# A change to a kernel

A Trainium2 kernel in Tile for eight cores. Each change is traced through the code before it is run; then its result is given, and at the end why.

## The inputs

From the reference program:

~~~python
D_MODEL = 1024
BATCH = 1
SEQ = 512
DEPTH = 1
D_MIX = D_MODEL
D_ATT = D_MIX // 2
D_HYENA = D_MIX - D_ATT
DIFF_HEAD_DIM = 64
V_HEAD_DIM = 2 * DIFF_HEAD_DIM
N_DIFF_HEADS = D_ATT // V_HEAD_DIM
N_HYENA_GROUPS = 8
HYENA_GROUP_DIM = D_HYENA // N_HYENA_GROUPS
D_IN = 3 * D_ATT + 3 * D_HYENA
HYENA_SHORT_CONV = 3
HYENA_EMB_DIM = 33
HYENA_FILTER_ORDER = 64
HYENA_DECAY_TARGET = 1e-2
HYENA_FAST_DECAY = 0.3
HYENA_SLOW_DECAY = 1.5
D_FF = 2816
REL_BUCKETS = 32
REL_MAX_DIST = 128
Q_BLOCK = 128
RMS_EPS = 1e-6
kernel_name = "hymba_diffattn_hyena_macaron_encoder"
F32 = jnp.float32
_drawn_inputs = setup_float32
def setup_float32(seed: int = 0) -> dict:
    key = jax.random.key(0)
    ks = iter(jax.random.split(key, 48))
    def nrm(shape, scale):
        return jax.random.normal(next(ks), shape, F32) * scale
    def gain(shape):
        return 1.0 + nrm(shape, 0.02)
    D, L, FO, E = D_MODEL, DEPTH, HYENA_FILTER_ORDER, HYENA_EMB_DIM
    return {
        "x": nrm((BATCH, SEQ, D), 1.0),
        "rel_bias": nrm((REL_BUCKETS, N_DIFF_HEADS), 0.2),
        "ffn1_norm": gain((L, D)),
        "ffn1_w_gate": nrm((L, D, D_FF), D ** -0.5),
        "ffn1_w_up": nrm((L, D, D_FF), D ** -0.5),
        "ffn1_w_down": nrm((L, D_FF, D), D_FF ** -0.5),
        "mix_norm": gain((L, D)),
        "w_in": nrm((L, D, D_IN), D ** -0.5),
        "lambda_q1": nrm((L, DIFF_HEAD_DIM), 0.1),
        "lambda_k1": nrm((L, DIFF_HEAD_DIM), 0.1),
        "lambda_q2": nrm((L, DIFF_HEAD_DIM), 0.1),
        "lambda_k2": nrm((L, DIFF_HEAD_DIM), 0.1),
        "diff_subln": gain((L, V_HEAD_DIM)),
        "hy_conv_w": nrm((L, HYENA_SHORT_CONV, 3 * D_HYENA), HYENA_SHORT_CONV ** -0.5),
        "hy_conv_b": nrm((L, 3 * D_HYENA), 0.02),
        "hy_f_w1": nrm((L, E, FO), E ** -0.5),
        "hy_f_b1": nrm((L, FO), 0.02),
        "hy_f_w2": nrm((L, FO, FO), FO ** -0.5),
        "hy_f_b2": nrm((L, FO), 0.02),
        "hy_f_w3": nrm((L, FO, FO), FO ** -0.5),
        "hy_f_b3": nrm((L, FO), 0.02),
        "hy_f_w4": nrm((L, FO, 2 * D_HYENA), FO ** -0.5),
        "hy_f_freq": gain((L, FO)),
        "hy_bias": nrm((L, D_HYENA), 1.0),
        "hy_out_norm": gain((L, D_HYENA)),
        "w_out": nrm((L, D_MIX, D), D_MIX ** -0.5),
        "ffn2_norm": gain((L, D)),
        "ffn2_w_gate": nrm((L, D, D_FF), D ** -0.5),
        "ffn2_w_up": nrm((L, D, D_FF), D ** -0.5),
        "ffn2_w_down": nrm((L, D_FF, D), D_FF ** -0.5),
        "final_norm": gain((D,)),
    }
def setup_float32(seed=0):
    import zlib
    import numpy as np
    out = dict(_drawn_inputs(seed))
    spreads = {}
    factors = {'ffn1_norm': 4.617,
     'lambda_k1': 8.0,
     'lambda_q2': 8.0,
     'diff_subln': 7.276,
     'hy_conv_b': 2.856,
     'hy_f_b1': 3.487,
     'hy_f_b2': 3.319,
     'hy_f_b3': 2.706,
     'hy_f_freq': 5.004,
     'hy_out_norm': 5.692,
     'ffn2_norm': 8.0,
     'final_norm': 2.777}
    for name, (base, spread) in spreads.items():
        noise = np.random.default_rng([zlib.crc32(name.encode()), seed]).standard_normal(out[name].shape)
        drawn = base * np.exp(spread * noise) if base else spread * noise
        out[name] = __import__('jax').numpy.asarray(drawn.astype(out[name].dtype))
    for name, factor in factors.items():
        out[name] = (out[name] * factor).astype(out[name].dtype)
    return out
def setup_inputs():
    return {k: jnp.asarray(v).astype(jnp.bfloat16) for k, v in setup_float32(0).items()}
~~~

## The kernel

This version passes the check below. Parts that the changes do not touch are left out, as marked.

~~~python
import math
import ml_dtypes
import numpy as np
import concourse.bass as bass
from concourse import mybir
from concourse.kernels.custom_comms import mesh
BF = mybir.dt.bfloat16
F32 = mybir.dt.float32
ACT = mybir.ActivationFunctionType
OP = mybir.AluOpType
AX = mybir.AxisListType
EPS = 1e-6
GROUPS = [list(range(8))]
LN_EXP = "natural_log_exp_and_others"
SILU = "silu_and_others"
def input_shard_spec():
    a = ("core_a", "core_b", "hbm")
    return {
        "ffn1_w_gate": (None, None, a),
        "ffn1_w_up": (None, None, a),
        "ffn1_w_down": (None, a, None),
        "ffn2_w_gate": (None, None, a),
        "ffn2_w_up": (None, None, a),
        "ffn2_w_down": (None, a, None),
        "hy_bias": (None, a),
        "hy_out_norm": (None, a),
    }
def _consts():
    bf = ml_dtypes.bfloat16
    n = np.arange(512)
    ang = 2 * np.pi * np.outer(n + 0.5, n + 0.5) / 1024
    cs = np.stack([np.cos(ang), np.sin(ang)]).astype(bf)
    L = 512
    t = np.linspace(0.0, 1.0, L, dtype=np.float32)[:, None]
    w = (2.0 * math.pi * np.arange(L, dtype=np.float32)[:, None] / L).astype(np.float32)
    f = np.linspace(1e-4, 15, 16, dtype=np.float32)[None, :]
    fw = (f * w).astype(np.float32)
    z = np.concatenate([t, np.cos(fw), -np.sin(fw)], axis=-1).astype(np.float32)
    zhi = z.astype(bf)
    zlo = (z - zhi.astype(np.float32)).astype(bf)
    zt = np.zeros((128, 512), bf)
    zt[0:33] = zhi.T
    zt[64:97] = zlo.T
    rel = np.arange(1024) - 511
    na = np.abs(rel)
    nf = np.maximum(na, 1).astype(np.float32)
    large = 8 + (np.log(nf / 8) / math.log(128 / 8) * 8).astype(np.int32)
    large = np.minimum(large, 15)
    bucket = np.where(rel > 0, 16, 0) + np.where(na < 8, na, large)
    oh = np.zeros((32, 1024), bf)
    oh[bucket, np.arange(1024)] = 1
    half = np.pi * (n + 0.5) / 1024
    cols = np.zeros((128, 12), np.float32)
    cols[:, 0:4] = (np.cos(half) / 512).reshape(4, 128).T
    cols[:, 4:8] = (np.sin(half) / 512).reshape(4, 128).T
    cols[:, 8:12] = -t[:, 0].reshape(4, 128).T
    max_decay = math.log(1e-2) / 0.3
    min_decay = math.log(1e-2) / 1.5
    deltas = np.abs(np.linspace(min_decay, max_decay, 512, dtype=np.float32))[None, :]
    ident = np.eye(128).astype(bf)
    flip = np.eye(128)[::-1].copy().astype(bf)
    return cs, zt, oh, cols, deltas, np.concatenate([ident, flip], axis=1)
I32 = mybir.dt.int32
def kernel(tc, ins, outs):
# ... lines 65 to 67 left out
    zt_d = nc.inline_tensor(zt_np, name="k_zt")
# ... lines 69 to 72 left out
    vec_d = nc.dram_tensor("bias_vec", [4, 1024], BF)
    seg = {"load": None, "insts": []}
    def order(a, b, sync=False):
        cls = mybir.DependencyClass.Sync if sync else mybir.DependencyClass.NoSync
        tc.add_manual_dep(a, b.name, mybir.DependencyInfo(cls, mybir.DependencyReason.DATA), reason="placed by hand")
    def ins_of(i):
        return getattr(i, "ins", i)
    def table(name):
        p = ins_of(nc.scalar.preload_act_table_set(name))
        for i in seg["insts"]:
            order(p, i)
        seg["load"], seg["insts"] = p, []
    def act(**kw):
        i = ins_of(nc.scalar.activation(**kw))
        order(i, seg["load"])
        seg["insts"].append(i)
        return i
    from contextlib import ExitStack
    with ExitStack() as st:
        cp = st.enter_context(tc.sbuf_pool(name="cp", bufs=1))
        wk = st.enter_context(tc.sbuf_pool(name="wk", bufs=2))
        w1p = st.enter_context(tc.sbuf_pool(name="w1p", bufs=1))
        pp = st.enter_context(tc.psum_pool(name="pp", bufs=8))
        TT, TS, STT = nc.vector.tensor_tensor, nc.vector.tensor_scalar, nc.vector.scalar_tensor_tensor
        mm = nc.tensor.matmul
        def ps(dtype=F32, n=512):
            return pp.tile([128, n], dtype, name="ps", tag="ps")
        hot = cp.tile([128, 512], BF, name="hot")
        nc.vector.memset(hot[:], 0.0)
        def warm(n, after=None, width=256):
            pt = ps()
            for _ in range(n):
                i = ins_of(mm(pt[:, 0:width], hot[:, 0:128], hot[:, 0:width], start=True, stop=True))
                if after is not None:
                    order(i, after)
        table(LN_EXP)
        xsrc = ins["x"][0].rearrange("(s h j) d -> h s j d", h=2, j=32)
        x = cp.tile([128, 4, 1024], BF, name="x")
        idn = cp.tile([128, 256], BF, name="idn")
        ident, flip = idn[:, 0:128], idn[:, 128:256]
        g1r = cp.tile([8, 128], BF, name="g1r")
        zt = cp.tile([128, 512], BF, name="zt")
        cols = cp.tile([128, 12], F32, name="cols")
        def load_x(eng, t):
            eng.dma_start(out=x[:, t, :], in_=xsrc[t // 2, 4 * (t % 2):4 * (t % 2) + 4])
        load_x(nc.sync, 0)
        nc.scalar.dma_start(out=idn[:], in_=idn_d[:, :])
        load_x(nc.sync, 1)
        nc.scalar.dma_start(out=g1r[:], in_=ins["ffn1_norm"][0].rearrange("(n p) -> n p", p=128))
        nc.scalar.dma_start(out=zt[:], in_=zt_d[:, :])
        ppid = nc.gpsimd.partition_id()
        va = cp.tile([4, 128], BF, name="va")
        for r, k in enumerate(["hy_f_b1", "hy_f_b2", "hy_f_b3", "hy_f_freq"]):
            nc.gpsimd.dma_start(out=va[r:r + 1, :].rearrange("p (a b) -> p a b", a=2),
                                in_=ins[k][:, :].unsqueeze(1).to_broadcast([1, 2, 64]))
        w1d = cp.tile([128, 2, 64], BF, name="w1d")
        nc.vector.memset(w1d[:], 0.0)
        wds = [w1d] + [cp.tile([128, 2, 64], BF, name=k) for k in ("w2d", "w3d")]
        for t, k, n in zip(wds, ("hy_f_w1", "hy_f_w2", "hy_f_w3"), (33, 64, 64)):
            for r in (0, 64):
                nc.gpsimd.dma_start(out=t[r:r + n], in_=ins[k][0].unsqueeze(1).to_broadcast([n, 2, 64]))
        w4d = cp.tile([128, 2, 64], BF, name="w4d")
        for r in (0, 64):
            nc.gpsimd.dma_start(out=w4d[r:r + 64], in_=ins["hy_f_w4"][0].rearrange("f (s c) -> f s c", s=2)[:, :, bass.ds(ppid * 64, 64)])
        def load_w(key, name):
            w = cp.tile([128, 8, 352], BF, name=name)
            nc.sync.dma_start(out=w[:], in_=ins[key][0].rearrange("(n p) d -> p n d", p=128))
            return w
        def load_d(p):
            wd = cp.tile([128, 3, 1024], BF, name=p + "wd")
            nc.sync.dma_start(out=wd[:, 0:2, :], in_=ins[p + "_w_down"][0, 0:256, :].rearrange("(n p) d -> p n d", p=128))
            nc.sync.dma_start(out=wd[:96, 2, :], in_=ins[p + "_w_down"][0, 256:352, :])
            return wd
        wgu1 = (load_w("ffn1_w_gate", "wg1"), load_w("ffn1_w_up", "wu1"))
        load_x(nc.sync, 2)
        load_x(nc.sync, 3)
# ... lines 149 to 152 left out
        rb = cp.tile([32, 4], BF, name="rb")
        nc.sync.dma_start(out=rb[:], in_=ins["rel_bias"][:, :])
        oh = cp.tile([32, 1024], BF, name="oh")
        nc.sync.dma_start(out=oh[:], in_=oh_d[:, :])
        xo = cp.tile([64, 1024], BF, name="xo")
        dl = cp.tile([128, 64], F32, name="dl")
        hb0 = cp.tile([1, 64], BF, name="hb0")
        vec = cp.tile([64, 128], BF, name="vec")
# ... lines 161 to 177 left out
        wm = cp.tile([128, 8, 576], BF, name="wm")
# ... lines 179 to 186 left out
        cs = cp.tile([128, 2, 4, 512], BF, name="cs")
# ... lines 188 to 191 left out
        eps = cp.tile([128, 1], F32, name="eps")
        nc.vector.memset(eps[:], EPS)
        ones_d = cp.tile([128, 128], BF, name="ones_d")
        nc.vector.memset(ones_d[:], 1.0 / 1024)
        ones_e = cp.tile([128, 128], BF, name="ones_e")
        nc.vector.memset(ones_e[:], 1.0 / 128)
        ones1 = cp.tile([128, 128], BF, name="ones1")
        nc.vector.memset(ones1[:], 1.0)
        bd64 = cp.tile([128, 128], BF, name="bd64")
        nc.vector.memset(bd64[:], 0.0)
        for c in (0, 64):
            nc.vector.memset(bd64[c:c + 64, c:c + 64], 1.0 / 64)
        def rsqrt(out, src, scale=1.0):
            act(out=out, in_=src, func=ACT.Ln, scale=scale, bias=eps[:])
            return act(out=out, in_=out, func=ACT.Exp, scale=-0.5)
        xT = [cp.tile([128, 8, 256], BF, name=f"xT{h}") for h in range(2)]
        def square_sum(t, ssq, on_act):
            junk = wk.tile([128, 1024], BF, name="junk")
            xi = x[:, t, :]
            if on_act:
                return ins_of(nc.scalar.activation(out=junk[:], in_=xi, func=ACT.Square, accum_out=ssq))
            return ins_of(STT(out=junk[:], in0=xi, scalar=1.0, in1=xi, op0=OP.mult, op1=OP.mult, accum_out=ssq))
        def stats(h, after=None):
            out = []
            for i in range(2):
                ssq = wk.tile([128, 1], F32, name="ssq")
# ... lines 218 to 220 left out
                rst = wk.tile([128, 1], F32, name="rst")
                rsqrt(rst[:], ssq[:], 1.0 / 1024)
                dgx = cp.tile([128, 128], BF, name=f"dgx{h}{i}")
# ... lines 224 to 226 left out
        def trans(h, dgx, nwarm):
            for i in range(2):
                for b in range(2):
                    pt = ps()
                    for d in range(4):
                        last = mm(pt[:, d * 128:(d + 1) * 128], x[:, 2 * h + i, (4 * b + d) * 128:(4 * b + d + 1) * 128], dgx[i][:], start=True, stop=True)
                    if i == 1 and b == 1:
                        for d in range(4):
                            evac = nc.scalar.activation(out=xT[h][:, 4 * b + d, i * 128:(i + 1) * 128], in_=pt[:, d * 128:(d + 1) * 128],
                                                 func=ACT.Copy, scale=g1c[:, 4 * b + d:4 * b + d + 1])
                    else:
                        TT(out=xT[h][:, 4 * b:4 * b + 4, i * 128:(i + 1) * 128], in0=pt[:].rearrange("p (d t) -> p d t", d=4),
                           in1=g1c[:, 4 * b:4 * b + 4].unsqueeze(2).to_broadcast([128, 4, 128]), op=OP.mult)
                if nwarm:
                    warm(nwarm, ins_of(last))
            return ins_of(evac)
        MW = (128, 128, 96)
        def gate_up(w, mov, m, h, between=None):
            mw = MW[m]
            pgu = []
            for ww in w:
                pt = ps()
                for k in range(8):
                    mm(pt[:mw, 0:256], ww[:, k, m * 128:m * 128 + mw], mov(k), start=k == 0, stop=k == 7)
                pgu.append(pt)
                if between is not None and len(pgu) == 1:
                    between()
            s = wk.tile([128, 256], BF, name="silu")
            act(out=s[:mw], in_=pgu[0][:mw, 0:256], func=ACT.Silu)
            TT(out=h[:mw, m, :], in0=pgu[1][:mw, 0:256], in1=s[:mw], op=OP.mult)
        def hidden():
            return wk.tile([128, 3, 256], BF, name="hid")
        def down(wd, h, name, stream):
            y = wk.tile([128, 8, 8, 32], BF, name="y")
            r = wk.tile([128, 8, 256], BF, name="yr")
            for b in range(4):
                pt = ps()
                for e in range(2):
                    d = 2 * b + e
                    for m in range(3):
                        last = mm(pt[:, e * 256:(e + 1) * 256], wd[:MW[m], m, d * 128:(d + 1) * 128], h[:MW[m], m, :], start=m == 0, stop=m == 2)
                dst, src = y[:, :, 2 * b:2 * b + 2, :], pt[:].rearrange("p (e s j) -> p s e j", e=2, s=8)
                if b % 2:
                    nc.scalar.copy(out=dst, in_=src)
                else:
                    nc.vector.tensor_copy(out=dst, in_=src)
            mesh.tile_mesh_alltoall_device(tc, r[:], y[:].rearrange("p s d t -> p s (d t)"), replica_groups=GROUPS, stream=stream)
            return r, ins_of(last)
        def reduce_add(r, res, out):
            pt = ps()
            for i in range(8):
                last = mm(pt[:, 0:256], ident, r[:, i, :], start=i == 0, stop=i == 7)
            reduce_add.mm = ins_of(last)
            return ins_of(STT(out=out, in0=pt[:, 0:256].rearrange("p (a b) -> p a b", a=8), scalar=0.5, in1=res, op0=OP.mult, op1=OP.add))
        def norm(xx, gcol, out, nh):
            sq = wk.tile([128, nh, 8, 32], BF, name=f"sq{nh}")
            sqi = ins_of(nc.scalar.activation(out=sq[:], in_=xx, func=ACT.Square))
            if norm.root is not None:
                order(sqi, norm.root)
            pm = ps()
            n = nh * 32
            for d in range(8):
                norm.last = mm(pm[:, 0:n], ones_d[:], sq[:, :, d, :], start=d == 0, stop=d == 7)
            xg = wk.tile([128, nh, 8, 32], F32, name=f"xg{nh}")
            for h in range(nh):
                TT(out=xg[:, h], in0=xx[:, h], in1=gcol.unsqueeze(2).to_broadcast([128, 8, 32]), op=OP.mult)
            rs = wk.tile([128, nh, 32], F32, name=f"rs{nh}")
            norm.root = rsqrt(rs[:].rearrange("p a b -> p (a b)"), pm[:, 0:n])
            for h in range(nh):
                last = TT(out=out[h], in0=xg[:, h], in1=rs[:, h].unsqueeze(1).to_broadcast([128, 8, 32]), op=OP.mult)
            return ins_of(last)
        norm.root = None
        def gather(h, out, stream):
            mesh.tile_mesh_allgather_device(tc, out.rearrange("p r d t -> p r (d t)"), h.rearrange("p d t -> p (d t)"),
                                            "R p f -> S p R f", replica_groups=GROUPS, stream=stream)
        warm(8, width=512)
        pg = ps(BF, 1024)
        nc.tensor.transpose(pg[:, 0:8], g1r[:, :], ident[0:8, 0:8])
        g1c = cp.tile([128, 8], F32, name="g1c")
        nc.vector.tensor_copy(out=g1c[:], in_=pg[:, 0:8])
        dgA = stats(0)
        evacA = trans(0, dgA, 5)
        dgB = stats(1, evacA)
        table(SILU)
        mov1 = [lambda k, h=h: xT[h][:, k, :] for h in range(2)]
        hA, hB = hidden(), hidden()
        MAGIC = 12582912.0
        def mlp(l, cur):
            pt = ps()
            mm(pt[:], wds[l][:].rearrange("p a b -> p (a b)"), cur[:], start=True, stop=True)
            tt = w1p.tile([128, 512], F32, name="tt")
            TS(out=tt[:], in0=pt[:], scalar1=fs[:], scalar2=fb[:, l:l + 1], op0=OP.mult, op1=OP.add)
            kk = w1p.tile([128, 512], F32, name="kk")
            TS(out=kk[:], in0=tt[:], scalar1=MAGIC, scalar2=-MAGIC, op0=OP.add, op1=OP.add)
            TT(out=tt[:], in0=tt[:], in1=kk[:], op=OP.subtract)
            a = w1p.tile([128, 512], F32, name="sina")
            act(out=a[:], in_=tt[:], func=ACT.Sin, scale=6.283185)
            nx = w1p.tile([128, 512], BF, name="nx")
            nc.scalar.copy(out=nx[:], in_=a[:])
            TT(out=nx[64:128], in0=a[64:128], in1=nx[64:128], op=OP.subtract)
            return nx
        mids = []
        gate_up(wgu1, mov1[0], 0, hA)
        gate_up(wgu1, mov1[0], 1, hA)
        pg = ps(BF, 1024)
        nc.tensor.transpose(pg[:, 0:4], va[:, :], ident[0:4, 0:4])
        fv = cp.tile([128, 4], F32, name="fv")
        nc.vector.tensor_copy(out=fv[:], in_=pg[:, 0:4])
        fs = cp.tile([128, 1], F32, name="fs")
        TS(out=fs[:], in0=fv[:, 3:4], scalar1=1.0 / (2 * math.pi), scalar2=None, op0=OP.mult)
        fb = cp.tile([128, 3], F32, name="fb")
        TS(out=fb[:], in0=fv[:, 0:3], scalar1=fs[:], scalar2=None, op0=OP.mult)
        cur = mlp(0, zt)
        gate_up(wgu1, mov1[0], 2, hA)
        trans(1, dgB, 0)
        gate_up(wgu1, mov1[1], 0, hB, between=lambda: mids.append(mlp(1, cur)))
        cur = mids[0]
        rA, _ = down(wd1, hA, "A", "a")
        cur = mlp(2, cur)
        bv = cp.tile([4, 1024], BF, name="bv")
        for i in range(2):
            pt = ps()
            mm(pt[0:4, :], rb[:], oh[:, i * 512:(i + 1) * 512], start=True, stop=True)
            nc.scalar.copy(out=bv[:, i * 512:(i + 1) * 512], in_=pt[0:4, :])
        nc.sync.dma_start(out=vec_d[:, :], in_=bv[:])
        bias = cp.tile([128, 2, 512], BF, name="bias")
        for qt in range(2):
            base = head * 1024 + (511 - 64 * 7 - 32 * qt - 15) - (pid % 2) * 16
            nc.sync.dma_start(out=bias[:, qt, :], in_=bass.AP(vec_d, base, [[64, 8], [1, 16], [1, 512]]))
        gate_up(wgu1, mov1[1], 1, hB)
        xoT = cp.tile([128, 2, 8, 32], F32, name="xoT")
        po = ps(BF, 1024)
        for d in range(8):
            nc.tensor.transpose(po[:, d * 64:(d + 1) * 64], xo[:, d * 128:(d + 1) * 128], ident[0:64, 0:64])
        nc.scalar.copy(out=xoT[:], in_=po[:, 0:512].rearrange("p (d h j) -> p h d j", d=8, h=2))
        pg = ps(BF, 1024)
        nc.tensor.transpose(pg[:, 0:64], vec[:, :], ident[0:64, 0:64])
        vc = cp.tile([128, 64], F32, name="vc")
        nc.vector.tensor_copy(out=vc[:], in_=pg[:, 0:64])
        gmc, g2c, gfc = (vc[:, 8 * i:8 * i + 8] for i in range(3))
        x1 = cp.tile([128, 2, 8, 32], F32, name="x1")
        hm = cp.tile([128, 2, 8, 8, 32], BF, name="agath")
        hs = [cp.tile([128, 8, 32], BF, name=f"hs{h}") for h in range(2)]
        gate_up(wgu1, mov1[1], 2, hB, between=lambda: reduce_add(rA, xoT[:, 0], x1[:, 0]))
        table(LN_EXP)
        ph = ps()
        for i in range(4):
            mm(ph[:, i * 128:(i + 1) * 128], cur[:, i * 128:(i + 1) * 128], w4d[:].rearrange("p a b -> p (a b)"), start=True, stop=True)
        dec = cp.tile([128, 4, 64], F32, name="dec")
        for i in range(4):
            act(out=dec[:, i, :], in_=dl[:], func=ACT.Exp, scale=cols[:, 8 + i:9 + i])
        hd = cp.tile([128, 4, 2, 64], F32, name="hd")
        for s in range(2):
            TT(out=hd[:, :, s, :], in0=ph[:].rearrange("p (i s c) -> p i s c", i=4, s=2)[:, :, s, :], in1=dec[:], op=OP.mult)
        nc.vector.memset(hd[0:1, 0, 1, :], 0.0)
        TT(out=hd[0:1, 0, 0, :], in0=hd[0:1, 0, 0, :], in1=hb0[:], op=OP.add)
        pm_t = cp.tile([128, 4, 2, 64], BF, name="pm_t")
        TT(out=pm_t[:, :, 0, :], in0=hd[:, :, 0, :], in1=hd[:, :, 1, :], op=OP.add)
        TT(out=pm_t[:, :, 1, :], in0=hd[:, :, 0, :], in1=hd[:, :, 1, :], op=OP.subtract)
        rB, lastB = down(wd1, hB, "B", "b")
        norm(x1[:, 0:1], gmc, [hs[0][:]], 1)
        gather(hs[0][:], hm[:, 0], "a")
        fc = [ps(), ps()]
        for s in range(2):
            for f in range(4):
                for t in range(4):
                    kdft = ins_of(mm(fc[s][:, f * 128:(f + 1) * 128], cs[:, s, t, f * 128:(f + 1) * 128],
                                     pm_t[:, t].rearrange("p a b -> p (a b)"), start=t == 0, stop=t == 3))
        x1b = reduce_add(rB, xoT[:, 1], x1[:, 1])
        warm(7, reduce_add.mm)
        after = norm(x1[:, 1:2], gmc, [hs[1][:]], 1)
        gather(hs[1][:], hm[:, 1], "b")
        woa = cp.tile([128, 4, 1024], BF, name="woa")
        woh = cp.tile([128, 4, 1024], BF, name="woh")
        wg2 = cp.tile([128, 8, 352], BF, name="wg2")
        wu2 = cp.tile([128, 8, 352], BF, name="wu2")
        wd2 = cp.tile([128, 3, 1024], BF, name="wd2")
        for o, src in ((woh[:], ins["w_out"][0, 512:1024, :].rearrange("(n p) d -> p n d", p=128)),
                       (woa[:], ins["w_out"][0, 0:512, :].rearrange("(n p) d -> p n d", p=128)),
                       (wg2[:], ins["ffn2_w_gate"][0].rearrange("(n p) d -> p n d", p=128)),
                       (wu2[:], ins["ffn2_w_up"][0].rearrange("(n p) d -> p n d", p=128)),
                       (wd2[:, 0:2], ins["ffn2_w_down"][0, 0:256, :].rearrange("(n p) d -> p n d", p=128)),
                       (wd2[:96, 2, :], ins["ffn2_w_down"][0, 256:352, :])):
            order(ins_of(nc.sync.dma_start(out=o, in_=src)), after, sync=True)
        wgu2 = (wg2, wu2)
        lf = cp.tile([128, 2], F32, name="lf")
        nc.vector.memset(lf[:], 0.0)
        lh = cp.tile([128, 4], BF, name="lh")
        for i in range(2):
            TT(out=lf[0:64, i:i + 1], in0=vc[0:64, 34 + 2 * i:35 + 2 * i], in1=vc[0:64, 35 + 2 * i:36 + 2 * i], op=OP.mult)
        nc.vector.tensor_copy(out=lh[:, 0:2], in_=lf[:])
        TT(out=lh[:, 2:4], in0=lf[:], in1=lh[:, 0:2], op=OP.subtract)
        pl = ps()
        mm(pl[:, 0:2], ones1[:], lh[:, 0:2], start=True, stop=False)
        mm(pl[:, 0:2], ones1[:], lh[:, 2:4], start=False, stop=True)
        ls = cp.tile([128, 2], F32, name="ls")
        act(out=ls[:], in_=pl[:, 0:2], func=ACT.Exp)
        nlam = cp.tile([128, 1], F32, name="nlam")
        TS(out=nlam[:], in0=ls[:, 0:1], scalar1=0.2, scalar2=None, op0=OP.add)
        TT(out=nlam[:], in0=ls[:, 1:2], in1=nlam[:], op=OP.subtract)
        gs = cp.tile([128, 1], F32, name="gs")
        TS(out=gs[:], in0=vc[:, 33:34], scalar1=0.8, scalar2=None, op0=OP.mult)
        dg = cp.tile([128, 3, 128], BF, name="dg")
        for i in range(3):
            TS(out=dg[:, i], in0=ident, scalar1=vc[:, 24 + i:25 + i], scalar2=None, op0=OP.mult)
        dgb = cp.tile([128, 128], BF, name="dgb")
        TS(out=dgb[:], in0=ident, scalar1=vc[:, 27:28], scalar2=None, op0=OP.mult)
        dg0 = cp.tile([64, 3, 64], BF, name="dg0")
        for i in range(3):
            TS(out=dg0[:, i], in0=idn[0:64, 0:64], scalar1=vc[0:64, 28 + i:29 + i], scalar2=None, op0=OP.mult)
        zA = cp.tile([128, 514], BF, name="zA")
        z0 = cp.tile([64, 514], BF, name="z0")
        kT = cp.tile([128, 512], BF, name="kT")
        vT = cp.tile([128, 512], BF, name="vT")
        qT = cp.tile([128, 256], BF, name="qT")
        nc.vector.memset(zA[:], 0.0)
        nc.vector.memset(z0[:], 0.0)
        def proj(lo, w, mv, n=256):
            pt = ps()
            for k in range(8):
                proj.last = ins_of(mm(pt[:w, 0:n], wm[:, k, lo:lo + w], mv(k), start=k == 0, stop=k == 7))
            return pt
        def nat(ap, h):
            return ap.rearrange("p (r h j) -> p h r j", h=2, j=32)[:, h]
        def spread(dst, pt, w, h, on_act):
            dst, src = nat(dst, h), pt[:w, 0:256].rearrange("p (r j) -> p r j", j=32)
            if on_act:
                nc.scalar.copy(out=dst, in_=src)
            else:
                nc.vector.tensor_copy(out=dst, in_=src)
        movm = [lambda k, h=h: hm[:, h, :, k, :] for h in range(2)]
        qhalf = nc.tensor.partition_id() % 2
        def proj_z(h):
            spread(zA[:, 1:513], proj(384, 128, movm[h]), 128, h, True)
        def proj_k(h):
            spread(kT[:], proj(0, 128, movm[h]), 128, h, False)
        def proj_0(h):
            spread(z0[:, 1:513], proj(512, 64, movm[h]), 64, h, True)
        def proj_v(h):
            spread(vT[:], proj(256, 128, movm[h]), 128, h, False)
            return proj.last
        def proj_q(h):
            pq = proj(128, 128, lambda k: hm[:, h, :, k, bass.ds(qhalf * 16, 16)], 128)
            TS(out=qT[:, h * 128:(h + 1) * 128], in0=pq[:, 0:128], scalar1=0.125, scalar2=None, op0=OP.mult)
        sc = [cp.tile([128, 4, 2, 64], F32, name=f"sc{s}") for s in range(2)]
        for s in range(2):
            nc.scalar.copy(out=sc[s][:].rearrange("p a b c -> p (a b c)"), in_=fc[s][:])
        kr = cp.tile([128, 4, 64], F32, name="kr")
        ki = cp.tile([128, 4, 64], F32, name="ki")
        for f in range(4):
            cf, sf = cols[:, f:f + 1], cols[:, 4 + f:5 + f]
            t1 = wk.tile([128, 2, 64], F32, name="t1")
            order(ins_of(TS(out=t1[:, 0], in0=sc[1][:, f, 0], scalar1=sf, scalar2=None, op0=OP.mult)), x1b)
            TS(out=t1[:, 1], in0=sc[1][:, f, 1], scalar1=cf, scalar2=None, op0=OP.mult)
            STT(out=kr[:, f], in0=sc[0][:, f, 0], scalar=cf, in1=t1[:, 0], op0=OP.mult, op1=OP.add)
            STT(out=ki[:, f], in0=sc[0][:, f, 1], scalar=sf, in1=t1[:, 1], op0=OP.mult, op1=OP.subtract)
        proj_z(0)
        proj_q(0)
        proj_k(0)
        proj_0(0)
        last = proj_v(0)
        warm(6, last)
        proj_z(1)
        proj_q(1)
        sm = cp.tile([128, 4], F32, name="sm")
        nm = cp.tile([128, 4], F32, name="nm")
        rc = cp.tile([128, 4], F32, name="rc")
        P = [[cp.tile([128, 512], BF, name=f"P{qt}{c}") for c in range(2)] for qt in range(2)]
        def scores(qt, c):
            pt = ps()
            mm(pt[:], flip, bias[:, qt, :], start=True, stop=False)
            mm(pt[:], qT[c * 64:(c + 1) * 64, qt * 128:(qt + 1) * 128], kT[c * 64:(c + 1) * 64, :], start=False, stop=True)
            return qt, c, pt
        def soft(qt, c, pt):
            j = qt * 2 + c
            nc.vector.tensor_reduce(out=nm[:, j:j + 1], in_=pt[:], axis=AX.X, op=OP.max, negate=True)
            act(out=P[qt][c][:], in_=pt[:], func=ACT.Exp, bias=nm[:, j:j + 1], accum_out=sm[:, j:j + 1])
        aT = cp.tile([128, 4, 256], BF, name="aT")
        def weights(qt):
            c0 = 2 * qt
            nc.vector.reciprocal(out=rc[:, c0:c0 + 2], in_=sm[:, c0:c0 + 2])
            TT(out=rc[:, c0 + 1:c0 + 2], in0=rc[:, c0 + 1:c0 + 2], in1=nlam[:], op=OP.mult)
            dr = wk.tile([128, 2, 128], BF, name="dr")
            nc.scalar.activation(out=dr[:, 0], in_=ident, func=ACT.Copy, scale=rc[:, c0:c0 + 1])
            TS(out=dr[:, 1], in0=ident, scalar1=rc[:, c0 + 1:c0 + 2], scalar2=None, op0=OP.mult)
            pt = ps()
            for kb in range(4):
                for c in range(2):
                    last = mm(pt[:, kb * 128:(kb + 1) * 128], P[qt][c][:, kb * 128:(kb + 1) * 128], dr[:, c], start=c == 0, stop=c == 1)
            weights.mm = ins_of(last)
            (nc.vector.tensor_copy if qt else nc.scalar.copy)(
                out=aT[:].rearrange("p k (s q j) -> p q k s j", s=8, q=2)[:, qt], in_=pt[:].rearrange("p (k s j) -> p k s j", k=4, s=8))
        proj_k(1)
        pu = ps()
        for t in range(4):
            for i in range(3):
                mm(pu[:, t * 128:(t + 1) * 128], zA[:, t * 128 + i:t * 128 + i + 128], dg[:, i], start=i == 0, stop=False)
            mm(pu[:, t * 128:(t + 1) * 128], ones1[:], dgb[:], start=False, stop=True)
        puv = pu[:].rearrange("p (t s c) -> p t s c", t=4, s=2)
        u1 = cp.tile([128, 4, 64], BF, name="u1")
        nc.scalar.copy(out=u1[:], in_=puv[:, :, 0, :])
        vx = cp.tile([128, 4, 64], BF, name="vx")
        TT(out=vx[:], in0=puv[:, :, 1, :], in1=u1[:], op=OP.mult)
        soft(*scores(0, 0))
        soft(*scores(0, 1))
        pU = ps()
        for s in range(2):
            for f in range(4):
                o = (s * 4 + f) * 64
                for t in range(4):
                    mm(pU[:, o:o + 64], cs[:, s, t, f * 128:(f + 1) * 128], vx[:, t, :], start=t == 0, stop=t == 3)
        s10 = scores(1, 0)
        proj_0(1)
        uc, us = pU[:, 0:256], pU[:, 256:512]
        krf, kif = kr[:].rearrange("p a b -> p (a b)"), ki[:].rearrange("p a b -> p (a b)")
        ym = [w1p.tile([128, 256], BF, name=f"ym{i}") for i in range(4)]
        yf = cp.tile([128, 2, 256], BF, name="yf")
        TT(out=ym[0][:], in0=uc, in1=krf, op=OP.mult)
        TT(out=ym[1][:], in0=us, in1=kif, op=OP.mult)
        TT(out=yf[:, 0], in0=ym[0][:], in1=ym[1][:], op=OP.add)
        TT(out=ym[2][:], in0=us, in1=krf, op=OP.mult)
        TT(out=ym[3][:], in0=uc, in1=kif, op=OP.mult)
        TT(out=yf[:, 1], in0=ym[2][:], in1=ym[3][:], op=OP.subtract)
        s11 = scores(1, 1)
        pu0 = ps()
        for b in range(2):
            for i in range(3):
                mm(pu0[64 * b:64 * b + 64, 0:256], dg0[:, i], z0[:, 256 * b + i:256 * b + i + 256], start=i == 0, stop=i == 2)
        u0 = cp.tile([128, 256], F32, name="u0")
        nc.scalar.activation(out=u0[:], in_=pu0[:, 0:256], func=ACT.Identity, bias=vc[:, 31:32])
        py = ps()
        for s in range(2):
            for f in range(4):
                for b in range(2):
                    mm(py[64 * b:64 * b + 64, 0:256], yf[:, s, f * 64:(f + 1) * 64], cs[:, s, f, 256 * b:256 * b + 256], start=s + f == 0, stop=s + f == 4)
        proj_v(1)
        yx = cp.tile([128, 256], F32, name="yx")
        TT(out=yx[:], in0=py[:, 0:256], in1=u0[:], op=OP.mult)
        ysq = cp.tile([128, 256], BF, name="ysq")
        nc.scalar.activation(out=ysq[:], in_=yx[:], func=ACT.Square)
        soft(*s10)
        weights(0)
        pn = ps()
        mm(pn[:, 0:256], bd64[:], ysq[:], start=True, stop=True)
        soft(*s11)
        yr = cp.tile([128, 256], F32, name="yrs")
        act(out=yr[:], in_=pn[:, 0:256], func=ACT.Ln, bias=eps[:])
        act(out=yr[:], in_=yr[:], func=ACT.Exp, scale=-0.5)
        mh = cp.tile([64, 8, 64], BF, name="mh")
        for b in range(2):
            sl = slice(64 * b, 64 * b + 64)
            STT(out=mh[:, 4 * b:4 * b + 4, :].rearrange("p a b -> p (a b)"), in0=yx[sl], scalar=vc[sl, 32:33], in1=yr[sl], op0=OP.mult, op1=OP.mult)
        rh = cp.tile([128, 8, 64], BF, name="rh")
        mesh.tile_mesh_alltoall_device(tc, rh[0:64], mh[:], replica_groups=GROUPS, stream="a")
        pv = ps(BF, 1024)
        for t in range(4):
            nc.tensor.transpose(pv[:, t * 128:(t + 1) * 128], vT[:, t * 128:(t + 1) * 128], ident)
        v = cp.tile([128, 4, 128], BF, name="v")
        nc.vector.tensor_copy(out=v[:].rearrange("p a b -> p (a b)"), in_=pv[:, 0:512])
        weights(1)
        warm(4, weights.mm)
# ... lines 588 to 590 left out
        osq = cp.tile([128, 256], BF, name="osq")
# ... lines 592 to 594 left out
        orr = cp.tile([128, 256], F32, name="orr")
# ... lines 596 to 599 left out
        nc.scalar.copy(out=rhv[64:128, :, 0], in_=rhv[0:64, :, 1])
        ma = cp.tile([128, 8, 32], BF, name="ma")
        STT(out=ma[:].rearrange("p a b -> p (a b)"), in0=pO[:, 0:256], scalar=gs[:], in1=orr[:], op0=OP.mult, op1=OP.mult)
        ra = cp.tile([128, 8, 32], BF, name="ra")
        mesh.tile_mesh_alltoall_device(tc, ra[:], ma[:], replica_groups=GROUPS, stream="b")
        rav = ra[:].rearrange("p (h a) (q j) -> p h q a j", a=2, q=2)
        x2 = cp.tile([128, 2, 8, 32], F32, name="x2")
        def wout(w, mov, nk, res, dst):
            px = ps()
            for d in range(8):
                for k in range(nk):
                    last = mm(px[:, d * 64:(d + 1) * 64], w[:, k, d * 128:(d + 1) * 128], mov[:, k], start=k == 0, stop=k == nk - 1)
            for h in range(2):
                TT(out=dst[:, h], in0=px[:].rearrange("p (d h j) -> p h d j", d=8, h=2)[:, h], in1=res[:, h], op=OP.add)
            return ins_of(last)
        x2h = cp.tile([128, 2, 8, 32], F32, name="x2h")
        wout(woh, rhv[:, :, 0], 4, x1, x2h)
        lastW = wout(woa, rav, 4, x2h, x2)
        h2 = cp.tile([128, 2, 8, 8, 32], BF, name="agath")
        hs2 = [cp.tile([128, 8, 32], BF, name=f"hs2{h}") for h in range(2)]
# ... lines 620 to 625 left out
        hA, hB = hidden(), hidden()
        x3 = cp.tile([128, 2, 8, 32], F32, name="x3")
        def finish(h, r):
            reduce_add(r, x2[:, h], x3[:, h])
            yo = wk.tile([128, 8, 32], BF, name="yo")
# ... lines 631 to 635 left out
            yt = wk.tile([128, 256], BF, name="yt")
            nc.vector.tensor_copy(out=yt[:], in_=ptt[:, 0:256])
            ya = cp.tile([128, 8, 256], BF, name=f"ya{h}", tag=f"xT{h}")
# ... lines 639 to 645 left out
        rA, _ = down(wd2, hA, "A", "a")
# ... lines 647 to 653 left out
~~~

## The check

Each version is built for the chip and then run in the instruction-level simulator with its race detector on. The run must end, and the outputs must be finite and agree with the reference within bounds. A version can fail by a data race, a semaphore race, a deadlock, NaN or inf, wrong values, a read of memory that it has not written, or a refusal by the build. The simulator fills memory that was never written with NaN and refuses most reads of bytes that still belong to an earlier tile. Tile gives a tile its slot at its first write; tiles of one tag take their slots in the order in which the code first writes them, while other ready work may be reordered; a deadlock over slots is found when the kernel is built.

## Change 1, to the kernel above

~~~diff
--- before.py
+++ after.py
@@ -38,9 +38,10 @@
     z = np.concatenate([t, np.cos(fw), -np.sin(fw)], axis=-1).astype(np.float32)
     zhi = z.astype(bf)
     zlo = (z - zhi.astype(np.float32)).astype(bf)
-    zt = np.zeros((128, 512), bf)
-    zt[0:33] = zhi.T
-    zt[64:97] = zlo.T
+    zt = np.zeros((128, 2, 256), bf)
+    for b in range(2):
+        zt[64 * b:64 * b + 33, 0] = zhi[256 * b:256 * b + 256].T
+        zt[64 * b:64 * b + 33, 1] = zlo[256 * b:256 * b + 256].T
     rel = np.arange(1024) - 511
     na = np.abs(rel)
     nf = np.maximum(na, 1).astype(np.float32)
@@ -111,7 +112,7 @@
         idn = cp.tile([128, 256], BF, name="idn")
         ident, flip = idn[:, 0:128], idn[:, 128:256]
         g1r = cp.tile([8, 128], BF, name="g1r")
-        zt = cp.tile([128, 512], BF, name="zt")
+        zt = cp.tile([128, 2, 256], BF, name="zt")
         cols = cp.tile([128, 12], F32, name="cols")
         def load_x(eng, t):
             eng.dma_start(out=x[:, t, :], in_=xsrc[t // 2, 4 * (t % 2):4 * (t % 2) + 4])
@@ -119,18 +120,17 @@
         nc.scalar.dma_start(out=idn[:], in_=idn_d[:, :])
         load_x(nc.sync, 1)
         nc.scalar.dma_start(out=g1r[:], in_=ins["ffn1_norm"][0].rearrange("(n p) -> n p", p=128))
-        nc.scalar.dma_start(out=zt[:], in_=zt_d[:, :])
+        nc.scalar.dma_start(out=zt[:], in_=zt_d[:, :, :])
         ppid = nc.gpsimd.partition_id()
         va = cp.tile([4, 128], BF, name="va")
         for r, k in enumerate(["hy_f_b1", "hy_f_b2", "hy_f_b3", "hy_f_freq"]):
             nc.gpsimd.dma_start(out=va[r:r + 1, :].rearrange("p (a b) -> p a b", a=2),
                                 in_=ins[k][:, :].unsqueeze(1).to_broadcast([1, 2, 64]))
-        w1d = cp.tile([128, 2, 64], BF, name="w1d")
-        nc.vector.memset(w1d[:], 0.0)
-        wds = [w1d] + [cp.tile([128, 2, 64], BF, name=k) for k in ("w2d", "w3d")]
+        wds = [cp.tile([128, 128], BF, name=k) for k in ("w1d", "w2d", "w3d")]
         for t, k, n in zip(wds, ("hy_f_w1", "hy_f_w2", "hy_f_w3"), (33, 64, 64)):
+            nc.vector.memset(t[:], 0.0)
             for r in (0, 64):
-                nc.gpsimd.dma_start(out=t[r:r + n], in_=ins[k][0].unsqueeze(1).to_broadcast([n, 2, 64]))
+                nc.gpsimd.dma_start(out=t[r:r + n, r:r + 64], in_=ins[k][0])
         w4d = cp.tile([128, 2, 64], BF, name="w4d")
         for r in (0, 64):
             nc.gpsimd.dma_start(out=w4d[r:r + 64], in_=ins["hy_f_w4"][0].rearrange("f (s c) -> f s c", s=2)[:, :, bass.ds(ppid * 64, 64)])
@@ -253,7 +253,7 @@
                     between()
             s = wk.tile([128, 256], BF, name="silu")
             act(out=s[:mw], in_=pgu[0][:mw, 0:256], func=ACT.Silu)
-            TT(out=h[:mw, m, :], in0=pgu[1][:mw, 0:256], in1=s[:mw], op=OP.mult)
+            return ins_of(TT(out=h[:mw, m, :], in0=pgu[1][:mw, 0:256], in1=s[:mw], op=OP.mult))
         def hidden():
             return wk.tile([128, 3, 256], BF, name="hid")
         def down(wd, h, name, stream):
@@ -313,19 +313,19 @@
         MAGIC = 12582912.0
         def mlp(l, cur):
             pt = ps()
-            mm(pt[:], wds[l][:].rearrange("p a b -> p (a b)"), cur[:], start=True, stop=True)
-            tt = w1p.tile([128, 512], F32, name="tt")
-            TS(out=tt[:], in0=pt[:], scalar1=fs[:], scalar2=fb[:, l:l + 1], op0=OP.mult, op1=OP.add)
-            kk = w1p.tile([128, 512], F32, name="kk")
+            for p in range(2):
+                mm(pt[:, 0:256], wds[l][:], cur[:, p, :], start=p == 0, stop=p == 1)
+            tt = w1p.tile([128, 256], F32, name="tt")
+            nc.scalar.activation(out=tt[:], in_=pt[:, 0:256], func=ACT.Identity, scale=fs[:], bias=fb[:, l:l + 1])
+            kk = w1p.tile([128, 256], F32, name="kk")
             TS(out=kk[:], in0=tt[:], scalar1=MAGIC, scalar2=-MAGIC, op0=OP.add, op1=OP.add)
             TT(out=tt[:], in0=tt[:], in1=kk[:], op=OP.subtract)
-            a = w1p.tile([128, 512], F32, name="sina")
+            a = w1p.tile([128, 256], F32, name="sina")
             act(out=a[:], in_=tt[:], func=ACT.Sin, scale=6.283185)
-            nx = w1p.tile([128, 512], BF, name="nx")
-            nc.scalar.copy(out=nx[:], in_=a[:])
-            TT(out=nx[64:128], in0=a[64:128], in1=nx[64:128], op=OP.subtract)
+            nx = wk.tile([128, 2, 256], BF, name="nx")
+            nc.scalar.copy(out=nx[:, 0], in_=a[:])
+            TT(out=nx[:, 1], in0=a[:], in1=nx[:, 0], op=OP.subtract)
             return nx
-        mids = []
         gate_up(wgu1, mov1[0], 0, hA)
         gate_up(wgu1, mov1[0], 1, hA)
         pg = ps(BF, 1024)
@@ -339,10 +339,9 @@
         cur = mlp(0, zt)
         gate_up(wgu1, mov1[0], 2, hA)
         trans(1, dgB, 0)
-        gate_up(wgu1, mov1[1], 0, hB, between=lambda: mids.append(mlp(1, cur)))
-        cur = mids[0]
+        gate_up(wgu1, mov1[1], 0, hB)
+        cur = mlp(1, cur)
         rA, _ = down(wd1, hA, "A", "a")
-        cur = mlp(2, cur)
         bv = cp.tile([4, 1024], BF, name="bv")
         for i in range(2):
             pt = ps()
@@ -354,6 +353,7 @@
             base = head * 1024 + (511 - 64 * 7 - 32 * qt - 15) - (pid % 2) * 16
             nc.sync.dma_start(out=bias[:, qt, :], in_=bass.AP(vec_d, base, [[64, 8], [1, 16], [1, 512]]))
         gate_up(wgu1, mov1[1], 1, hB)
+        cur = mlp(2, cur)
         xoT = cp.tile([128, 2, 8, 32], F32, name="xoT")
         po = ps(BF, 1024)
         for d in range(8):
@@ -367,22 +367,27 @@
         x1 = cp.tile([128, 2, 8, 32], F32, name="x1")
         hm = cp.tile([128, 2, 8, 8, 32], BF, name="agath")
         hs = [cp.tile([128, 8, 32], BF, name=f"hs{h}") for h in range(2)]
-        gate_up(wgu1, mov1[1], 2, hB, between=lambda: reduce_add(rA, xoT[:, 0], x1[:, 0]))
+        part = []
+        hid = gate_up(wgu1, mov1[1], 2, hB, between=lambda: part.append(reduce_add(rA, xoT[:, 0], x1[:, 0])))
+        order(part[0], hid)
         table(LN_EXP)
         ph = ps()
         for i in range(4):
-            mm(ph[:, i * 128:(i + 1) * 128], cur[:, i * 128:(i + 1) * 128], w4d[:].rearrange("p a b -> p (a b)"), start=True, stop=True)
+            sl = slice(64 * (i // 2), 64 * (i // 2) + 64)
+            for p in range(2):
+                mm(ph[:, i * 128:(i + 1) * 128], cur[sl, p, (i % 2) * 128:(i % 2 + 1) * 128], w4d[sl].rearrange("p a b -> p (a b)"),
+                   start=p == 0, stop=p == 1)
         dec = cp.tile([128, 4, 64], F32, name="dec")
         for i in range(4):
             act(out=dec[:, i, :], in_=dl[:], func=ACT.Exp, scale=cols[:, 8 + i:9 + i])
         hd = cp.tile([128, 4, 2, 64], F32, name="hd")
         for s in range(2):
-            TT(out=hd[:, :, s, :], in0=ph[:].rearrange("p (i s c) -> p i s c", i=4, s=2)[:, :, s, :], in1=dec[:], op=OP.mult)
+            order(ins_of(TT(out=hd[:, :, s, :], in0=ph[:].rearrange("p (i s c) -> p i s c", i=4, s=2)[:, :, s, :], in1=dec[:], op=OP.mult)), hid)
         nc.vector.memset(hd[0:1, 0, 1, :], 0.0)
-        TT(out=hd[0:1, 0, 0, :], in0=hd[0:1, 0, 0, :], in1=hb0[:], op=OP.add)
+        order(ins_of(TT(out=hd[0:1, 0, 0, :], in0=hd[0:1, 0, 0, :], in1=hb0[:], op=OP.add)), hid)
         pm_t = cp.tile([128, 4, 2, 64], BF, name="pm_t")
-        TT(out=pm_t[:, :, 0, :], in0=hd[:, :, 0, :], in1=hd[:, :, 1, :], op=OP.add)
-        TT(out=pm_t[:, :, 1, :], in0=hd[:, :, 0, :], in1=hd[:, :, 1, :], op=OP.subtract)
+        order(ins_of(TT(out=pm_t[:, :, 0, :], in0=hd[:, :, 0, :], in1=hd[:, :, 1, :], op=OP.add)), hid)
+        order(ins_of(TT(out=pm_t[:, :, 1, :], in0=hd[:, :, 0, :], in1=hd[:, :, 1, :], op=OP.subtract)), hid)
         rB, lastB = down(wd1, hB, "B", "b")
         norm(x1[:, 0:1], gmc, [hs[0][:]], 1)
         gather(hs[0][:], hm[:, 0], "a")
@@ -413,27 +418,27 @@
         nc.vector.memset(lf[:], 0.0)
         lh = cp.tile([128, 4], BF, name="lh")
         for i in range(2):
-            TT(out=lf[0:64, i:i + 1], in0=vc[0:64, 34 + 2 * i:35 + 2 * i], in1=vc[0:64, 35 + 2 * i:36 + 2 * i], op=OP.mult)
-        nc.vector.tensor_copy(out=lh[:, 0:2], in_=lf[:])
-        TT(out=lh[:, 2:4], in0=lf[:], in1=lh[:, 0:2], op=OP.subtract)
+            order(ins_of(TT(out=lf[0:64, i:i + 1], in0=vc[0:64, 34 + 2 * i:35 + 2 * i], in1=vc[0:64, 35 + 2 * i:36 + 2 * i], op=OP.mult)), hid)
+        order(ins_of(nc.vector.tensor_copy(out=lh[:, 0:2], in_=lf[:])), hid)
+        order(ins_of(TT(out=lh[:, 2:4], in0=lf[:], in1=lh[:, 0:2], op=OP.subtract)), hid)
         pl = ps()
         mm(pl[:, 0:2], ones1[:], lh[:, 0:2], start=True, stop=False)
         mm(pl[:, 0:2], ones1[:], lh[:, 2:4], start=False, stop=True)
         ls = cp.tile([128, 2], F32, name="ls")
         act(out=ls[:], in_=pl[:, 0:2], func=ACT.Exp)
         nlam = cp.tile([128, 1], F32, name="nlam")
-        TS(out=nlam[:], in0=ls[:, 0:1], scalar1=0.2, scalar2=None, op0=OP.add)
-        TT(out=nlam[:], in0=ls[:, 1:2], in1=nlam[:], op=OP.subtract)
+        order(ins_of(TS(out=nlam[:], in0=ls[:, 0:1], scalar1=0.2, scalar2=None, op0=OP.add)), hid)
+        order(ins_of(TT(out=nlam[:], in0=ls[:, 1:2], in1=nlam[:], op=OP.subtract)), hid)
         gs = cp.tile([128, 1], F32, name="gs")
-        TS(out=gs[:], in0=vc[:, 33:34], scalar1=0.8, scalar2=None, op0=OP.mult)
+        order(ins_of(TS(out=gs[:], in0=vc[:, 33:34], scalar1=0.8, scalar2=None, op0=OP.mult)), hid)
         dg = cp.tile([128, 3, 128], BF, name="dg")
         for i in range(3):
-            TS(out=dg[:, i], in0=ident, scalar1=vc[:, 24 + i:25 + i], scalar2=None, op0=OP.mult)
+            order(ins_of(TS(out=dg[:, i], in0=ident, scalar1=vc[:, 24 + i:25 + i], scalar2=None, op0=OP.mult)), hid)
         dgb = cp.tile([128, 128], BF, name="dgb")
-        TS(out=dgb[:], in0=ident, scalar1=vc[:, 27:28], scalar2=None, op0=OP.mult)
+        order(ins_of(TS(out=dgb[:], in0=ident, scalar1=vc[:, 27:28], scalar2=None, op0=OP.mult)), hid)
         dg0 = cp.tile([64, 3, 64], BF, name="dg0")
         for i in range(3):
-            TS(out=dg0[:, i], in0=idn[0:64, 0:64], scalar1=vc[0:64, 28 + i:29 + i], scalar2=None, op0=OP.mult)
+            order(ins_of(TS(out=dg0[:, i], in0=idn[0:64, 0:64], scalar1=vc[0:64, 28 + i:29 + i], scalar2=None, op0=OP.mult)), hid)
         zA = cp.tile([128, 514], BF, name="zA")
         z0 = cp.tile([64, 514], BF, name="z0")
         kT = cp.tile([128, 512], BF, name="kT")
@@ -477,7 +482,7 @@
             cf, sf = cols[:, f:f + 1], cols[:, 4 + f:5 + f]
             t1 = wk.tile([128, 2, 64], F32, name="t1")
             order(ins_of(TS(out=t1[:, 0], in0=sc[1][:, f, 0], scalar1=sf, scalar2=None, op0=OP.mult)), x1b)
-            TS(out=t1[:, 1], in0=sc[1][:, f, 1], scalar1=cf, scalar2=None, op0=OP.mult)
+            order(ins_of(TS(out=t1[:, 1], in0=sc[1][:, f, 1], scalar1=cf, scalar2=None, op0=OP.mult)), x1b)
             STT(out=kr[:, f], in0=sc[0][:, f, 0], scalar=cf, in1=t1[:, 0], op0=OP.mult, op1=OP.add)
             STT(out=ki[:, f], in0=sc[0][:, f, 1], scalar=sf, in1=t1[:, 1], op0=OP.mult, op1=OP.subtract)
         proj_z(0)
@@ -485,9 +490,6 @@
         proj_k(0)
         proj_0(0)
         last = proj_v(0)
-        warm(6, last)
-        proj_z(1)
-        proj_q(1)
         sm = cp.tile([128, 4], F32, name="sm")
         nm = cp.tile([128, 4], F32, name="nm")
         rc = cp.tile([128, 4], F32, name="rc")
@@ -500,15 +502,15 @@
         def soft(qt, c, pt):
             j = qt * 2 + c
             nc.vector.tensor_reduce(out=nm[:, j:j + 1], in_=pt[:], axis=AX.X, op=OP.max, negate=True)
-            act(out=P[qt][c][:], in_=pt[:], func=ACT.Exp, bias=nm[:, j:j + 1], accum_out=sm[:, j:j + 1])
+            return act(out=P[qt][c][:], in_=pt[:], func=ACT.Exp, bias=nm[:, j:j + 1], accum_out=sm[:, j:j + 1])
         aT = cp.tile([128, 4, 256], BF, name="aT")
         def weights(qt):
             c0 = 2 * qt
             nc.vector.reciprocal(out=rc[:, c0:c0 + 2], in_=sm[:, c0:c0 + 2])
             TT(out=rc[:, c0 + 1:c0 + 2], in0=rc[:, c0 + 1:c0 + 2], in1=nlam[:], op=OP.mult)
             dr = wk.tile([128, 2, 128], BF, name="dr")
-            nc.scalar.activation(out=dr[:, 0], in_=ident, func=ACT.Copy, scale=rc[:, c0:c0 + 1])
-            TS(out=dr[:, 1], in0=ident, scalar1=rc[:, c0 + 1:c0 + 2], scalar2=None, op0=OP.mult)
+            for c in range(2):
+                TS(out=dr[:, c], in0=ident, scalar1=rc[:, c0 + c:c0 + c + 1], scalar2=None, op0=OP.mult)
             pt = ps()
             for kb in range(4):
                 for c in range(2):
@@ -517,6 +519,8 @@
             (nc.vector.tensor_copy if qt else nc.scalar.copy)(
                 out=aT[:].rearrange("p k (s q j) -> p q k s j", s=8, q=2)[:, qt], in_=pt[:].rearrange("p (k s j) -> p k s j", k=4, s=8))
         proj_k(1)
+        proj_z(1)
+        proj_q(1)
         pu = ps()
         for t in range(4):
             for i in range(3):
@@ -547,6 +551,8 @@
         TT(out=ym[2][:], in0=us, in1=krf, op=OP.mult)
         TT(out=ym[3][:], in0=uc, in1=kif, op=OP.mult)
         TT(out=yf[:, 1], in0=ym[2][:], in1=ym[3][:], op=OP.subtract)
+        weights(0)
+        soft(*s10)
         s11 = scores(1, 1)
         pu0 = ps()
         for b in range(2):
@@ -563,12 +569,10 @@
         yx = cp.tile([128, 256], F32, name="yx")
         TT(out=yx[:], in0=py[:, 0:256], in1=u0[:], op=OP.mult)
         ysq = cp.tile([128, 256], BF, name="ysq")
-        nc.scalar.activation(out=ysq[:], in_=yx[:], func=ACT.Square)
-        soft(*s10)
-        weights(0)
+        ysqi = ins_of(nc.scalar.activation(out=ysq[:], in_=yx[:], func=ACT.Square))
         pn = ps()
         mm(pn[:, 0:256], bd64[:], ysq[:], start=True, stop=True)
-        soft(*s11)
+        order(soft(*s11), ysqi)
         yr = cp.tile([128, 256], F32, name="yrs")
         act(out=yr[:], in_=pn[:, 0:256], func=ACT.Ln, bias=eps[:])
         act(out=yr[:], in_=yr[:], func=ACT.Exp, scale=-0.5)
~~~

### Trace

1. The hunks in order.
 - `_consts`: `zt` becomes `(128, 2, 256)`. Half b of the positions sits on partitions 64b to 64b+32, with hi in plane 0 and lo in plane 1.
 - SBUF `zt` and its DMA take the same three-dimensional shape.
 - `w1d`, `w2d` and `w3d` become [128,128] with a memset and two diagonal DMAs each.
 - `gate_up` returns its last TT.
 - `mlp`: two accumulating matmuls into `pt[:, 0:256]`, the affine step on ScalarE, w1p tiles halved, and `nx` moved to wk as [128,2,256].
 - `mlp(1)` and `mlp(2)` move later; `mids` is removed.
 - `part`/`hid`: a manual order is placed on the STT of `reduce_add`.
 - `ph` is filled by eight matmuls on 64 partitions each.
 - `hd`, `pm_t`, `lf`, `lh`, `nlam`, `gs`, `dg`, `dgb` and `dg0` are ordered after `hid`; the second `t1` write after `x1b`.
 - `warm(6, last)` is removed; `proj_z(1)` and `proj_q(1)` move after `proj_k(1)`.
 - `soft` returns its activation; `weights` builds both `dr` planes on VectorE; `weights(0)` and `soft(*s10)` move up; `soft(*s11)` is ordered after `ysqi`.

2. Do the filter inputs still line up? For b=1, `zt[64:97, 0] = zhi[256:512].T`, which is 33 × 256 on both sides. `w1d[64:97, 64:128]` holds w1 and the rest is zero, so output partition 64+o at column c is position 256+c. Both planes accumulate with `start=p == 0, stop=p == 1`. Layers 1 and 2 use `w2d[r:r+64, r:r+64]` and `w3d[r:r+64, r:r+64]` with off-diagonal blocks set by `nc.vector.memset(t[:], 0.0)`. Memset and DMA overlap in bytes, so Tile orders them. `zt` is fully written by the DMA. Values and written bytes are right.

3. Is the new affine step legal? `nc.scalar.activation(out=tt[:], in_=pt[:, 0:256], func=ACT.Identity, scale=fs[:], bias=fb[:, l:l + 1])` reads PSUM on ScalarE with per-partition fp32 operands. `fs` and `fb` are written before `mlp(0, zt)`, and `va` carries the 64 values twice, so all 128 partitions are valid. The Trainium skill's ScalarE page says identity is in every table set, so calling outside `act` selects no wrong table.

4. Does `nx` in wk run out of slots? There are three `nx` tiles on two slots. The third reuses the first's slot, whose last readers are the matmuls of `mlp(1)`, earlier in program order. The third is read by `ph`. No cycle. wk grows by 2048 bytes per partition, while w1p loses 3 × 1024 for `tt`, `kk`, `sina` and 1024 for `nx`, so space shrinks.

5. Can `order(part[0], hid)` make a cycle? It puts the STT of `reduce_add`, written earlier, after the closing TT of `gate_up`. That TT needs `pgu[1]`, the Silu output and `hB`, none of which reads `x1[:, 0]`. The `reduce_add` PSUM tile is held until the STT, but `pgu[1]` is the very next "ps" tile and with eight slots can take another free one. Both instructions are on VectorE and no path returns from the STT to `hid`. The remaining `hid` orders put later instructions after an earlier one, so they add no backward edge.

6. `ph` now. `sl = slice(64 * (i // 2), 64 * (i // 2) + 64)`.
 - i=0: partitions 0–63, `cur[0:64, p, 0:128]`, into `ph[:, 0:128]`.
 - i=1: partitions 0–63, columns 128:256 of each plane, into `ph[:, 128:256]`.
 - i=2: partitions 64–127, `cur[64:128, p, 0:128]`, into `ph[:, 256:384]`.
 - i=3: partitions 64–127, into `ph[:, 384:512]`.

 Position block i lands in column block i, and `w4d` is loaded at both r=0 and r=64, so the arithmetic is right. Does each `start` spoil an earlier group? The groups run to completion one after another and use disjoint columns; clearing bits does not clear data, so finished sums stay.

7. Are those writes safe against each other? `ph` is [128,512] fp32, exactly 2 KiB, one bank. Operands at partitions 0–63 occupy row groups 0 and 1 of the array; operands at 64–127 occupy row groups 2 and 3. The second matmul of i=1 and the first of i=2 are adjacent in the code, write all 128 output partitions of the same bank, and sit in different row tiles. The Trainium skill's PSUM page states that different row tiles cannot access the same bank at the same time, that software must synchronise them, and that doing so raises the collision error even between two TensorE writes. Its TensorE page gives matmuls in different row groups starting about 4 ns apart, running concurrently.

8. Does anything order the pair? Tile gives two TensorE instructions on one tile queue order only, which does not separate row tiles. i=2 reads the same `cur` and `w4d` as i=1, so it has no later data to wait for, and no `order` is attached to these matmuls. Another matmul scheduled between would be chance, and the code asks for none. In-order completion does not help, since the overlap is during streaming. So the bank conflict is open.

9. Does the earlier code have the same shape? The old `ph` matmuls used all 128 partitions of `cur`. `scores` uses 64-partition operands at c*64, but each call has its own `ps()` tile, and its first matmul there spans 128 rows, sharing row groups with the second. `pu0` uses 64 rows always from partition 0, and differs in column tile. `py` uses full rows. `down` mixes 128 and 96 rows, which overlap. So `ph` is the only printed place where disjoint row tiles share a bank.

10. The attention moves. `weights(0)` needs `sm[:, 0:2]` from `soft(0,0)` and `soft(0,1)`, both earlier. `dr` is written whole by two TS instructions. `order(soft(*s11), ysqi)`: `ysqi` depends on `yx`, on `py` and on `u0`, none of which needs P[1][1]. The s11 tile is held across `pu0`, `py`, the `proj_v` tile, `pn`, `pv` and the `weights(1)` tile, six later tiles, so no slot is needed back before `weights(1)` consumes P[1][1]. This holds without a deadlock. `proj_z(1)` still precedes the `pu` reads of `zA`, and `proj_q(1)` precedes `scores(1, 0)`.

11. Weighing. Inputs, shapes, slots, table sets and manual orders close. What stays open is the pair in steps 6 to 8: two back-to-back TensorE writes from row tiles 0–63 and 64–127 into the one bank of `ph`, with nothing but queue order between them. It arises wherever the two issue adjacently, which the code's order gives. The forecast is a PSUM bank conflict reported as a race; the remaining doubt is whether the detector judges two TensorE writes to disjoint columns this way.

Verdict before the run: it fails with a data race (chance of passing: 24 in 100).

### Result

The version failed with a data race.

~~~text
concourse.bass_interp.WorkerRaceCondition: Worker process crashed during simulation: 1 (exit code 1), 2 (exit code 1), 3 (exit code 1), 4 (exit code 1), 5 (exit code 1), 6 (exit code 1), 7 (exit code 1)
Worker 1 raised bass_rust.PsumBankConflict: PSUM bank conflict (core 0): PE WRITE(ps_574) and the earlier PE WRITE(ps_574) both use PSUM bank 5, partitions 0-31, and nothing orders them: the earlier instruction is PE instruction #402 and engine PE is only synchronized with PE instructions through #344. PSUM collision: two Tensor Engine matmuls from different row tiles (stationary operands at SBUF partitions 0 and 64, tiling mode 64x128) write the same PSUM bank quadrant (partitions 0-127 and 0-127) without ordering. The PE array runs different row tiles of one tiling mode concurrently; on trn2 [cut]
Prior Instruction I-578 :  PE Matmult out=[dt.float32@ps_574_set+128:[[512, 128], [1, 128]]] in=[dt.bfloat16@w4d_138_set:[[128, 64], [1, 128]], dt.bfloat16@nx_520_set+384:[[512, 64], [1, 128]]] start_tensor_calc=False stop_tensor_calc=True tile_size=(64, 128) tile_position=(0, 0) ldweights=False  layer=timed_kernel
Current Instruction I-579 :  PE Matmult wait:S[DMASW3_88]>=32 out=[dt.float32@ps_574_set+256:[[512, 128], [1, 128]]] in=[dt.bfloat16@w4d_138_set+8192:[[128, 64], [1, 128]], dt.bfloat16@nx_520_set+32768:[[512, 64], [1, 128]]] start_tensor_calc=True stop_tensor_calc=False tile_size=(64, 128) tile_position=(64, 0) ldweights=False  layer=timed_kernel
Prior Instruction Traceback:
File "kernel.py", line 378, in kernel
mm(ph[:, i * 128:(i + 1) * 128], cur[sl, p, (i % 2) * 128:(i % 2 + 1) * 128], w4d[sl].rearrange("p a b -> p (a b)"),
~~~

## Trying a fix

Steps 6 to 8 found it: I-578 is i=1 with p=1 (row tile 0, columns from 128) and I-579 is i=2 with p=0 (row tile 64, columns from 256), both in ps_574, bank 5; #402 is unsynchronized past #344. Here each row tile of `ph` gets its own bank.

~~~diff
--- before.py
+++ after.py
@@ -372,9 +372,9 @@
         order(part[0], hid)
         table(LN_EXP)
-        ph = ps()
+        ph = [ps(), ps()]
         for i in range(4):
             sl = slice(64 * (i // 2), 64 * (i // 2) + 64)
             for p in range(2):
-                mm(ph[:, i * 128:(i + 1) * 128], cur[sl, p, (i % 2) * 128:(i % 2 + 1) * 128], w4d[sl].rearrange("p a b -> p (a b)"),
+                mm(ph[i // 2][:, (i % 2) * 128:(i % 2 + 1) * 128], cur[sl, p, (i % 2) * 128:(i % 2 + 1) * 128], w4d[sl].rearrange("p a b -> p (a b)"),
                    start=p == 0, stop=p == 1)
         dec = cp.tile([128, 4, 64], F32, name="dec")
@@ -383,5 +383,7 @@
         hd = cp.tile([128, 4, 2, 64], F32, name="hd")
         for s in range(2):
-            order(ins_of(TT(out=hd[:, :, s, :], in0=ph[:].rearrange("p (i s c) -> p i s c", i=4, s=2)[:, :, s, :], in1=dec[:], op=OP.mult)), hid)
+            for g in range(2):
+                order(ins_of(TT(out=hd[:, 2 * g:2 * g + 2, s, :], in0=ph[g][:, 0:256].rearrange("p (i s c) -> p i s c", i=2, s=2)[:, :, s, :],
+                                in1=dec[:, 2 * g:2 * g + 2, :], op=OP.mult)), hid)
         nc.vector.memset(hd[0:1, 0, 1, :], 0.0)
         order(ins_of(TT(out=hd[0:1, 0, 0, :], in0=hd[0:1, 0, 0, :], in1=hb0[:], op=OP.add)), hid)
~~~

Blocks 0 and 1 now fill one tile from row tile 0, blocks 2 and 3 another from row tile 64, and two live tiles never share a bank. The four products cover the same elements of hd. One more "ps" tile takes a slot; both ph slots are free once hd is formed, before pm_t. A numerical or later ordering fault hidden by the early stop remains possible. Chance of passing: 84 in 100.

The patched version passed the check.

The run confirms that one bank per row tile removes the conflict and that the rest of the change passes with it; the patched version was not run on a chip. The patch cures the fault. It gives up one more "ps" slot and splits two products into four, but leaves the two row tiles free to overlap. "#402 is unsynchronized past #344" blurs the message: #402 is the earlier write, and #344 is how far PE is synchronized with itself.

## Why change 1 failed

The message and the Trainium skill's PSUM page give the deciding rule: different row tiles of one tiling mode run concurrently and may not write one bank quadrant unordered, even on disjoint columns. Before the change each matmul into `ph` contracted over all 128 partitions, so there was no second row tile.

A chip would be harmed: the skill measured error 1004 for such pairs at four or more fp32 columns, and these write 128.

The trace in hindsight. The forecast was right. Steps 6 to 8 decided it, and the result settles the doubt in step 11 whether disjoint columns would be reported. Steps 8 and 10 each hold a false statement. Step 8 says that i=2 reads the same `w4d` as i=1 and has no later data to wait for: i=2 reads `w4d[64:128]`, which a separate DMA fills, and its first matmul carries a DMA wait; that wait does not order it after i=1, so the conclusion of step 8 stands. Step 10 has the s11 tile held across "six later tiles". The list there names `pu0`, `py`, `proj_v`, `pn`, `pv` and the `weights(1)` tile, but `P[1][1]` is written by `soft(*s11)`, which stands before `pv`; the s11 tile is last read there, so four tiles (`pu0`, `py`, `proj_v`, `pn`) come between. The conclusion of no deadlock stands. That the rest of the change passes the check is shown by the patched version.

To carry over. When a matmul's contraction is split over partition ranges such as 0–63 and 64–127, check whether any two matmuls from different row tiles of one tiling mode, adjacent or not, write the same quadrant of one PSUM bank with only queue order between them, since queue order does not separate them even on disjoint columns.
